# A change to a kernel

A Trainium2 kernel in raw Bass. Each change is traced through the code before it is run; then its result is given, and at the end why.

## The inputs

From the reference program:

~~~python
D_MODEL = 1024
BATCH = 1
SEQ = 128
DEPTH = 2
DEC_BATCH = 1
DEC_SEQ = 256
PAST_LEN = 128
GRID_W = 64
N_RG = (DEPTH + 1) // 2
N_GLA = DEPTH // 2
N_ADA = 6
EPS = 1e-6
D_RNN = D_MODEL
CONV_W = 4
CONV_LEFT = 2
RG_BLOCKS = 16
RG_BW = D_RNN // RG_BLOCKS
RG_C = 8.0
GLA_HEADS = 4
GLA_DK = D_MODEL // 2 // GLA_HEADS
GLA_DV = D_MODEL // GLA_HEADS
GLA_QK = GLA_HEADS * GLA_DK
GLA_V = GLA_HEADS * GLA_DV
GLA_RANK = 16
GLA_TAU = 16.0
GLA_CHUNK = 64
GLA_IN = 2 * GLA_QK + 2 * GLA_V + 2 * GLA_RANK
PEER_HEADS = 8
PEER_NKEYS = 128
PEER_N = PEER_NKEYS * PEER_NKEYS
PEER_DKEY = 256
PEER_HALF = PEER_DKEY // 2
PEER_TOPK = 16
PEER_BLOCK = 128
kernel_name = 'hybrid_rglru_gla_peer_diffusion_step'
~~~

The reference program's inputs, by name, type and shape:

~~~text
x_prompt: float32 [1, 128, 1024]
x_sample: float32 [1, 256, 1024]
state_rglru: float32 [1, 1, 2, 1024]
state_gla: float32 [1, 1, 2, 4, 128, 256]
c: float32 [1, 1024]
c_ctx: float32 [1024]
norm1_g: float32 [2, 1024]
norm2_g: float32 [2, 1024]
ada_w: float32 [2, 1024, 6144]
ada_b: float32 [2, 6144]
peer_wq: float32 [2, 1024, 2048]
peer_k1: float32 [2, 8, 128, 128]
peer_k2: float32 [2, 8, 128, 128]
peer_u: float32 [2, 16384, 1024]
peer_v: float32 [2, 16384, 1024]
rg_w_in: float32 [1, 1024, 2048]
rg_conv_w: float32 [1, 4, 1024]
rg_conv_b: float32 [1, 1024]
rg_wa: float32 [1, 2, 16, 64, 64]
rg_ba: float32 [1, 2, 1024]
rg_wi: float32 [1, 2, 16, 64, 64]
rg_bi: float32 [1, 2, 1024]
rg_lambda: float32 [1, 2, 1024]
rg_w_out: float32 [1, 1024, 1024]
gla_w_in: float32 [1, 1024, 3104]
gla_w_alpha: float32 [1, 2, 16, 512]
gla_b_alpha: float32 [1, 2, 512]
gla_norm_g: float32 [1, 1024]
gla_w_out: float32 [1, 1024, 1024]
final_norm_g: float32 [1024]
~~~

## The kernel

This version passes the check below. Parts that the changes do not touch are left out, as marked.

~~~python
from contextlib import ExitStack
import concourse.bass as bass
from concourse import mybir
P = 128
D = 1024
C = D // P
TP, TS = 128, 256
T = TP + TS
NT = T // P
DEPTH = 2
NMOD = 6
GRID_W = 64
# ... lines 13 to 21 left out
CH = 64
# ... lines 23 to 25 left out
PH, NK, TOPK = 8, 128, 16
NEXP = NK * NK
NB = NT * PH
RS, DS = 10, 8
HALF = P // 2
PARTS = [range(4 * i, 4 * i + 4) for i in range(4)]
NBLK = DEPTH * NB
# ... lines 33 to 57 left out
TURN = [SLOT[:k].count(SLOT[k]) for k in range(len(SEQ))]
BEFORE = [max([i for i in range(k) if SLOT[i] == SLOT[k]], default=None) for k in range(len(SEQ))]
LAST_IN = {slot: max(k for k in range(_more) if SLOT[k] == slot) for slot in (SLABS, SLABS + 1)}
WIDTH, TILES, FIRST = (TP, TS), (1, 2), (0, 1)
CHUNKS = ((((0,), (1,)), 2), (((0, 1, 2), (3, 2, 1)), 4))
BASE = (4 * PH, 4 * NB)
ITEMS = ([("wq0", h) for h in range(PH)] + [("gla0", j) for j in range(16)] + [("wq1", h) for h in range(PH)]
         + [("gla1", j) for j in range(16)] + [("wq2", h) for h in range(PH)])
ITEM_AT = {item: m for m, item in enumerate(ITEMS)}
# ... lines 67 to 73 stand in the diff
    at = {slot: [] for slot in range(1, 30)}
    at[1], at[3] = ["ss2"], ["z"]
    at[4], at[5] = ["la0", "la1", "la2", "la3"], ["la4", "la5", "la6", "la7"]
    for i, slot in enumerate(QK_SLOTS):
# ... lines 78 to 81 left out
    at[12] = ["kt3"] * s + at[12]
    at[12] += [f"att{i}" for i in range(TILES[s])]
# ... lines 84 to 86 left out
    at[14] = u[1] + two["g"][0]
    at[15] = two["o"][0] + two["g"][1]
    at[16] = u[2] + ["oss0"]
    at[17] = two["o"][1] + u[3]
    at[18] = ["oss1"] + two["g"][2] + two["o"][2]
    at[19] = two["g"][3] + two["o"][3] + ["oss2"]
    at[20] = ["oss3"]
# ... lines 94 to 103 stand in the diff
             "att_ev": 1, "u_mm": 16, "gla_state": 16, "o_mm": 8, "o_ev": 16, "oss_mm": 4, "o_sd": 4, "o_rstd": 4,
             "g_mm": 8, "g_ev": 8, "og_ready": 4, "out_mm": 8, "out_ev": 8, "rt_mm": 2, "rt_ev": 2}
def use_kind(name):
    return name.rstrip("0123456789.")
def done_after(s, n):
    kind = use_kind(USES[s][n])
    count = sum(use_kind(name) == kind for name in USES[s][:n + 1])
    return DONE_BY[kind], (2 * count if kind == "o" else count) + s * BY_PROMPT[DONE_BY[kind]]
IN_TWOS = ("la", "u", "g", "o", "out")
USES = [psum_uses(s) for s in range(2)]
# ... lines 114 to 126 left out
ROOMS = [rooms(s) for s in range(2)]
# ... lines 128 to 136 left out
        self.eng, self.sem, self.n = eng, sem, 0
# ... lines 138 to 145 left out
def build(nc, x_t, pos_t, vecs, ident_d, mask_d, iota_d, keys_t, ada_w, peer_wq, peer_uv, rg_w_in,
          rg_wa, rg_wi, rg_w_out, gla_w_in, gla_w_z, w_alpha, state_gla, gla_w_out, y_t, st_rg, st_gla):
    ctx = ExitStack()
    with ctx:
# ... lines 150 to 152 left out
        def sem(name):
            if name not in sems:
                sems[name] = ctx.enter_context(nc.semaphore(name))
            return sems[name]
# ... lines 157 to 161 left out
        keys = sb("keys", [P, 2 * PH * NK])
        vec = sb("vec", [P, V_END])
        ident = sb("ident", [P, P])
        ident2 = sb("ident2", [P, HALF])
        ones = sb("ones", [P, P])
        zrow = sb("zrow", [1, P])
        iota16 = sb("iota16", [P, TOPK])
        cond = sb("cond", [P, C, 2])
        mods_of = [sb(f"mods{i}", [P, NMOD * C, 2]) for i in range(DEPTH)]
        gs_of = [sb(f"gs{i}", [P, 2, C, 2]) for i in range(DEPTH)]
# ... lines 172 to 201 left out
        score = [slabs[:, 0:2 * PH * NK].rearrange("p (h f t k) -> p h f t k", h=PH, f=2, t=1),
                 slabs[:, 2 * PH * NK:6 * PH * NK].rearrange("p (h f t k) -> p h f t k", h=PH, f=2, t=2)]
# ... lines 204 to 210 left out
        hseg = [cols(area[:, 0:C * TP], TP), cols(area[:, C * TP:C * T], TS)]
        zT = [gap[0:2 * RANK, 0:n] for n in WIDTH]
        wz = gap[:, 256:512].rearrange("p (c n) -> p c n", c=C)
        xtok_of = [xtok[:, 0:D], xtok[:, D:3 * D]]
        wal = [xtok_of[0][0:2 * RANK, :], area[0:2 * RANK, 0:D]]
        s_room, p_room = slabs[:, 2 * PH * NK:6 * PH * NK], slabs[:, 0:2 * PH * NK]
        la = [area[:, C * TP:C * TP + 1024], xtok_of[1]]
# ... lines 218 to 223 left out
        kst_tok = [xtok_of[0].rearrange("p (d t f) -> p d t f", d=2, t=1),
# ... lines 225 to 236 left out
        cand, cand2 = small[:, 512:512 + TOPK * TOPK], sb("cand2", [P, TOPK * TOPK])
        v12 = sb("v12", [P, 2, TOPK])
        i12u = sb("i12u", [P, 2, TOPK], U32)
        i12 = sb("i12", [P, 2, TOPK])
        posu = sb("posu", [P, TOPK], U32)
        abu = sb("abu", [P, 2, TOPK], U32)
        ab = sb("ab", [P, 2, TOPK])
        onehot = small[:, 0:2 * TOPK * TOPK]
        e12 = sb("e12", [P, 2, TOPK])
        sc = [sb(f"sc{i}", [P, TOPK]) for i in range(4)]
# ... lines 247 to 249 left out
        ex = [sb(f"ex{i}", [P, TOPK]) for i in range(4)]
        idx = [sb(f"idx{i}", [P, TOPK], U32) for i in range(4)]
        dots = [sb(f"dots{i}", [P, TOPK]) for i in range(NT)]
        gelu = [sb(f"gelu{i}", [P, TOPK]) for i in range(NT)]
        wts = [sb(f"wts{i}", [P, TOPK]) for i in range(NT)]
        psum = ctx.enter_context(nc.psum_tensor("psum", [P, 8 * 512], F32))
        bank = [psum[:, i * 512:(i + 1) * 512] for i in range(8)]
        acc = [psum[:, i * D:(i + 1) * D] for i in range(2)]
        SUMS = {0: bank[4], 1: bank[4], 2: bank[0]}
        def use_bank(s, name):
            b, _, o = ROOMS[s][0][USE_AT[s][name]]
            return bank[b][:, o:512]
# ... lines 262 to 264 left out
        vec_in, const_in, x_in, pos_in, bd_in, mask_in = (
            sem(n) for n in ("vec_in", "const_in", "x_in", "pos_in", "bd_in", "mask_in"))
        keys_in, w_in = sem("keys_in"), [sem(f"w_in{i}") for i in range(2)]
        SEG = [(0, TP), (TP, T)]
# ... lines 269 to 275 stand in the diff
            layer, rest = divmod(b, NB)
            t, h = divmod(rest, PH)
            return layer, t, h
        block = ctx.enter_context(nc.Block())
        @block.sync
        def _(sp):
# ... lines 282 to 288 left out
            def stream(first, end):
                for k in range(first, end):
# ... lines 291 to 296 left out
            def wait_item(m):
# ... lines 298 to 301 left out
                elif j < 4:
                    sp.wait_ge(sem("qk_mm"), 2 * j + 2 + s * BY_PROMPT["qk_mm"])
                elif j < 8:
                    sp.wait_ge(sem("v_mm"), TILES[s] * (j - 3) + s * BY_PROMPT["v_mm"])
                elif j < 12:
                    sp.wait_ge(sem("g_mm"), 2 * (j - 8) + 2 + s * BY_PROMPT["g_mm"])
                else:
                    sp.wait_ge(sem("out_mm"), 2 * (j - 12) + 2 + s * BY_PROMPT["out_mm"])
# ... lines 310 to 314 left out
            for m, (kind, j) in enumerate(ITEMS):
                if m == 1:
                    sp.wait_ge(sem("rg_out_mm"), C)
                elif m >= 2:
# ... lines 319 to 327 left out
                elif kind in ("wq1", "wq2") and j == 1:
# ... lines 329 to 337 left out
        def _(pool):
            pool.memset(area[:, 0:4 * C * P], 0.0).then_inc(sem("bd_zero"), 1)
            pool.memset(ones[:, :], 1.0).then_inc(sem("ones_set"), 1)
            pool.memset(zrow[:, :], 0.0).then_inc(sem("ones_set"), 1)
            rows_of = peer_uv.rearrange("l n d -> (l n) d")
            pool.wait_ge(sem("h_ready"), 32)
            for b in range(NBLK):
                pool.wait_ge(sem("idx_ready"), b + 1)
                rows = idx[b % 4]
                for j in range(TOPK):
                    n = b * TOPK + j
# ... lines 349 to 354 left out
        def _(act):
# ... lines 356 to 363 left out
            act.dma_start(ident[:, :], ident_d).then_inc(const_in, 16)
# ... lines 365 to 374 left out
            def rows(group):
# ... lines 376 to 378 left out
                act.activation(ada_rows, bank[5 + group % 3], ACT.Copy).then_inc(sem("ada_rows"), 1)
# ... lines 380 to 430 left out
            def query(h, half, t0=0):
                act.wait_ge(sem("q_mm0"), 2 * h + half + 1)
                act.activation(qT[half][:, t0 * P:T], bank[6 + half][:, t0 * P:T], ACT.Copy).then_inc(sem("q_ev0"), 1)
# ... lines 434 to 444 left out
            def tile_sum(k):
                act.wait_ge(row_free, PH * (k + 1) * TOPK)
                act.wait_ge(sem("tile_mm"), k)
                if k in (0, NT):
                    act.wait_ge(sem("q_ev0" if k == 0 else "og_ready"), 2 * PH if k == 0 else 2 * HEADS)
                for i in range(2):
                    act.activation(total[:, i, :], acc[i], ACT.Copy).then_inc(sem("acc_ev"), 1)
            def gla(s):
                n, at, g0 = WIDTH[s], BASE[s], USE_AT[s]
                def gs(name):
                    return sem(name)
                def past(name):
                    return s * BY_PROMPT[name]
                def norm_squares(i):
                    for c in range(C):
                        if i == 3:
                            yield at + 23 + c // 2
                            act.wait_ge(gs("out_ev"), c + 1 + past("out_ev"))
# ... lines 463 to 468 left out
                def modulate_part(i):
                    part = i - 2
                    for c in range(C):
                        if c % 2 == 0:
                            act.wait_ge(gs("gxn_ready"), 4 * part + c // 2 + 1 + past("gxn_ready"))
                        act.activation(hseg[s][:, c, :], hseg[s][:, c, :], ACT.Identity,
                                       scale=gs_of[1][:, part, c, s:s + 1],
                                       bias=mods_of[1][:, 3 * part * C + c, s:s + 1]).then_inc(gs("gh_ready"), 1)
# ... lines 477 to 489 left out
                def initial(h):
                    if h < 2:
                        act.wait_ge(gs("kt_mm"), 2 * TILES[s] + past("kt_mm"))
                        if h == 0:
                            act.wait_ge(gs("att_mm"), TILES[s] + past("att_mm"))
# ... lines 495 to 498 left out
                def final(h):
                    act.wait_ge(gs("gla_state"), 4 * (h + 1) + past("gla_state"))
                    for d in range(2):
                        act.dma_start(st_gla[d, h], state[0][h % 2][:, d, 1, :]).then_inc(sem(f"st_gla_out{h % 2}"), 16)
                def gate(h):
                    for i in range(2):
# ... lines 505 to 507 left out
                        act.activation(silu_g[s][h % 2][:, i, :], use_bank(s, f"g{h}.{i}")[:, 0:n], ACT.Silu
                                       ).then_inc(gs("g_ev"), 1)
                def output(h):
                    for i in range(2):
# ... lines 512 to 514 left out
                        act.activation(osq[s][i], use_bank(s, f"o{h}.{i}")[:, 0:n], ACT.Square).then_inc(gs("o_ev"), 1)
                        act.activation(oT[s][:, 2 * h + i, :], use_bank(s, f"o{h}.{i}")[:, 0:n], ACT.Copy
                                       ).then_inc(gs("o_ev"), 1)
                def head_deviation(h):
# ... lines 519 to 521 left out
                    act.activation(sd[:, 0:n], use_bank(s, f"oss{h}")[:, 0:n], ACT.Sqrt, scale=1.0 / DV,
                                   bias=vec[:, V_EPS:V_EPS + 1]).then_inc(gs("o_sd"), 1)
                yield at + 1
                act.wait_ge(sem("added"), (1, 3)[s])
                if s:
                    act.wait_ge(sem("s_mm1"), 2 * PH)
# ... lines 528 to 537 left out
                act.activation(zT[s], use_bank(s, "z")[0:2 * RANK, 0:n], ACT.Copy).then_inc(gs("z_ev"), 1)
# ... lines 539 to 563 left out
                for d in range(2):
                    last = CH - 1 if d == 0 else 0
                    act.activation(gdec[:, d * HEADS * nc_:(d + 1) * HEADS * nc_],
                                   bc[s][:, d * HEADS * n:(d + 1) * HEADS * n].rearrange("p (n i) -> p n i", i=CH)[:, :, last],
# ... lines 568 to 571 left out
                for slot in range(9, 15):
                    yield at + slot
                    while done < HEADS * TILES[s] and V_SLOTS[s][done] < slot:
                        v_copy(done)
                        done += 1
                    if slot in (12, 13):
                        for i in ((0, 1, 2), (3,))[slot - 12] if s else ((0, 1), ())[slot - 12]:
                            act.wait_ge(gs("kt_mm"), i + 1 + past("kt_mm"))
                            act.activation(kst_tok[s][:, i // TILES[s], i % TILES[s], :], use_bank(s, f"kt{i}"), ACT.Copy
# ... lines 581 to 612 left out
                output(3)
                yield at + 21
                head_deviation(3)
                yield from norm_squares(3)
# ... lines 617 to 636 stand in the diff
                                       bank[6 + half][:, 0:n].rearrange("p (t k) -> p t k", k=NK), ACT.Copy
                                       ).then_inc(sem("s_ev" + q), 1)
            def beside():
                for s in range(2):
                    yield from gla(s)
                    yield from late_queries(s)
            def peer():
# ... lines 644 to 646 left out
                for g in range(6):
                    act.wait_ge(sem("xt_mm"), g + 1)
                    act.activation(xtok[:, g * 512:(g + 1) * 512], bank[4 + g % 2], ACT.Copy).then_inc(sem("xt_ev"), 1)
# ... lines 650 to 658 left out
                for b in range(NBLK):
                    r = b % NT
                    for i, part in enumerate(PARTS):
                        p = slice(part[0], part[-1] + 1)
                        step = len(PARTS) * b + i
# ... lines 664 to 669 stand in the diff
                            if n >= DS:
                                act.wait_ge(row_free, n - DS + 1)
                            act.activation(diag[j % DS][:, :], ident2[:, :], ACT.Copy,
                                           scale=wts[r][:, j:j + 1]).then_inc(sem("diag_ready"), 1)
                        if i in (1, 2) and b + 2 < PH:
                            query(b + 2, i - 1)
                        elif i == 3 and b + 2 < PH:
# ... lines 677 to 684 stand in the diff
                tile_sum(DEPTH * NT - 1)
            squares(0)
            deviation(0)
            rows(0)
            modulate(0)
            act.wait_ge(sem("xpad_zero"), 1)
            for n in range(C):
                act.wait_ge(sem("rg_in_mm"), n + 1)
                act.activation(xpad[:, n, PAD_L:PAD_L + TP], bank[n % 4][:, 0:TP], ACT.Copy)
                act.activation(xpad[:, n, S0 + PAD_L:S0 + PAD_L + TS], bank[n % 4][:, TP:T], ACT.Copy
                               ).then_inc(sem("rg_in_ev"), 1)
            rows(1)
            for d in range(2):
                if d == 1:
                    rows(2)
                for kind, dst, col in ((0, g_a[d], V_BA), (1, g_i[d], V_BI)):
                    for c in range(C):
                        n = (2 * d + kind) * C + c
                        act.wait_ge(sem("rg_gate_mm"), n + 1)
                        act.activation(dst[:, c, :], bank[n % 4][:, 0:WX], ACT.Sigmoid,
# ... lines 705 to 720 left out
            for n in range(C):
                act.wait_ge(sem("rg_in_mm"), C + n + 1)
                act.activation(gate_br[:, n, :], bank[n % 4][:, 0:T], ACT.Gelu_apprx_tanh
# ... lines 724 to 733 left out
        def _(pe):
# ... lines 735 to 737 left out
            def ada_slabs(n):
                nonlocal ada_at
                for four in range(ada_at, ada_at + n, 4):
                    group = four // 8
                    out = bank[5 + group % 3]
                    if four % 8 == 0:
                        if group >= 3:
                            pe.wait_ge(sem("ada_rows"), group - 2)
                        pe.matmul(out, zrow[0:1, :], zrow[0:1, 0:1].to_broadcast([1, 512]), start=True, stop=True,
                                  skip_group_check=True)
                    o = four // SLABS % 2 * SW
                    for c in range(C):
                        for a in range(four, four + 4):
# ... lines 751 to 753 left out
                            mm = pe.matmul(out[32 * s:32 * s + 2, o:o + SW], cond[:, c, :], slab[SLOT[k]][:, c, :],
                                           start=False, stop=(c == C - 1), skip_group_check=True)
# ... lines 756 to 758 left out
            def ada_columns(group):
# ... lines 760 to 765 left out
                for i in range(4):
                    mm = pe.transpose(bank[4][:, i * P:(i + 1) * P], ada_rows[:, i * P:(i + 1) * P], ident[:, :])
# ... lines 768 to 786 left out
            def routing():
                for g in range(6):
                    if g >= 2:
                        pe.wait_ge(sem("xt_ev"), g - 1)
                    for i in range(4):
                        mm = pe.transpose(bank[4 + g % 2][:, i * P:(i + 1) * P],
                                          hP[:, (g % 2) * 4 + i, (g // 2) * P:(g // 2 + 1) * P], ident[:, :])
# ... lines 794 to 798 left out
            def gla(s):
                n, at, nt = WIDTH[s], BASE[s], TILES[s]
                steps, ends = CHUNKS[s]
                taken = 0
                def gs(name):
                    return sem(name)
                def past(name):
                    return s * BY_PROMPT[name]
                def take(name):
                    nonlocal taken
                    assert USES[s][taken] == name, (name, USES[s][taken])
                    for user in ROOMS[s][1][taken]:
                        said, count = done_after(s, user)
                        pe.wait_ge(sem(said), count)
                    taken += 1
                    return use_bank(s, name)
                def sum_squares(i):
                    out = take(f"ss{i}")
                    for c in range(C):
                        pe.wait_ge(gs("gsq_ready"), C * (i - 2) + c + 1 + past("gsq_ready"))
                        mm = pe.matmul(out[:, 0:n], ones[:, :], hseg[s][:, c, :], start=(c == 0), stop=(c == C - 1))
                    mm.then_inc(gs("gss_ready"), 1)
                def columns(name, i, item, rhs, signal):
                    out, slab_ = take(name), wait_item(f"gla{s}", item)
# ... lines 823 to 826 left out
                def q_and_k(i):
                    columns(f"qk{i}", i, i // 2, hseg[s], gs("qk_mm"))
                def decay(i):
                    if i == 0:
                        pe.wait_ge(gs("z_ev"), 1 + past("z_ev"))
                    pe.matmul(take(f"la{i}")[:, 0:n], wal[s][:, i * P:(i + 1) * P], zT[s], start=True, stop=True
                              ).then_inc(gs("la_mm"), 1)
                def values(i):
                    h, t = divmod(i, nt)
                    out, slab_ = take(f"v{i}"), wait_item(f"gla{s}", 4 + h)
                    for c in range(C):
                        mm = pe.matmul(out[:, 0:SW], hseg[s][:, c, t * P:(t + 1) * P], slab_[:, c, :],
                                       start=(c == 0), stop=(c == C - 1))
                    mm.then_inc(gs("v_mm"), 1)
                def turn_keys(i):
                    d, t = divmod(i, nt)
                    out = take(f"kt{i}")
                    pe.wait_ge(gs("kst_ready"), d + 1 + past("kst_ready"))
                    for h in range(HEADS):
                        o = (d * HEADS + h) * n + t * P
                        mm = pe.transpose(out[:, h * P:(h + 1) * P], labs[s][:, o:o + P], ident[:, :])
                    mm.then_inc(gs("kt_mm"), 1)
                def attention(t):
                    out = take(f"att{t}")
# ... lines 851 to 859 left out
                def updates(h):
                    i = 0
                    if h == 0:
                        pe.wait_ge(gs("kt_ev"), 2 * nt + past("kt_ev"))
                    pe.wait_ge(gs("v_ev"), nt * (h + 1) + past("v_ev"))
                    order = (((0, 1), (1, 0)), ((0, 1, 2), (3, 2, 1)))[s]
                    for d in range(2):
                        for k in order[d]:
# ... lines 868 to 870 left out
                            pe.matmul(take(f"u{h}.{i}")[:, 0:DV], kst_tok[s][r:r + CH, d, k // 2, h * P:(h + 1) * P],
# ... lines 872 to 874 left out
                def gate(h):
                    for i in range(2):
                        columns(f"g{h}.{i}", i, 8 + h, hseg[s], gs("g_mm"))
                def outputs(h):
                    pe.wait_ge(gs("gla_state"), n_updates(s) * (h + 1) + past("gla_state"))
                    pe.wait_ge(gs("att_ev"), nt + past("att_ev"))
# ... lines 881 to 883 left out
                    for v2 in range(2):
                        out = take(f"o{h}.{v2}")
                        vs = slice(v2 * P, (v2 + 1) * P)
                        for t in range(nt):
                            terms = [(t * P, P, vtok[s][:, t, h * DV + v2 * P:h * DV + (v2 + 1) * P], att2[s][t][:, h, :])]
                            for k in (2 * t, 2 * t + 1):
                                for d in range(2):
# ... lines 891 to 893 left out
                                    elif k != d:
                                        terms.append((k * CH, CH, st[:, d, 0, vs], la[s][:, o:o + CH]))
                            for i, (o, width, l, r) in enumerate(terms):
                                mm = pe.matmul(out[:, o:o + width], l, r, start=(i == 0),
                                               stop=(i == len(terms) - 1), skip_group_check=True)
                        mm.then_inc(gs("o_mm"), 1)
                def head_norm(h):
                    out = take(f"oss{h}")
                    pe.wait_ge(gs("o_ev"), 4 * h + 3 + past("o_ev"))
# ... lines 903 to 914 stand in the diff
                sum_squares(2)
                yield at + 3
                pe.wait_ge(sem("wz_in"), 32 * (s + 1))
                pe.wait_ge(gs("gh_ready"), C + past("gh_ready"))
                out = take("z")
                for c in range(C):
                    mm = pe.matmul(out[0:2 * RANK, 0:n], wz[:, c, :], hseg[s][:, c, :], start=(c == 0), stop=(c == C - 1))
                mm.then_inc(gs("z_mm"), 1)
                q_done = v_done = 0
                for slot in range(3, 14):
# ... lines 925 to 933 left out
                    while v_done < HEADS * nt and V_SLOTS[s][v_done] == slot:
# ... lines 935 to 939 left out
                    if slot == 12:
                        for t in range(nt):
# ... lines 942 to 965 left out
                for i in range(C):
                    yield at + 22 + i // 2
                    pe.wait_ge(gs("og_ready"), HEADS + past("og_ready"))
# ... lines 969 to 987 stand in the diff
                        pe.wait_ge(sem("s_ev" + q), 2 * h)
                    slab_ = wait_item("wq" + q, h)
                    for half in range(2):
                        for c in range(C):
# ... lines 992 to 997 stand in the diff
                        o = (2 * h + half) * NK
                        for t in range(TILES[s]):
# ... lines 1000 to 1005 stand in the diff
                    yield from late_queries(s)
            def peer():
                def first_tile(h):
                    slab_ = wait_item("wq0", h)
                    for half in range(2):
                        for c in range(C):
                            if h == 0:
                                pe.wait_ge(sem("h_ready"), 16 + c + 1)
                            mm = pe.matmul(bank[6 - 2 * h + half][:, 0:P], slab_[:, c, half * P:(half + 1) * P],
                                           hP[:, c, 0:P], start=(c == 0), stop=(c == C - 1))
                        mm.then_inc(sem("first_q_mm"), 1)
                def first_scores(h):
                    for half in range(2):
                        pe.wait_ge(sem("first_q_ev"), 2 * h + half + 1)
                        o = (2 * h + half) * NK
                        pe.matmul(bank[6 - 2 * h + half][:, 0:P], qT[half][:, h * P:(h + 1) * P], keys[:, o:o + NK],
                                  start=True, stop=True).then_inc(sem("first_s_mm"), 1)
                def queries(h, half, chunks=range(C), t0=0):
# ... lines 1024 to 1027 left out
                    for c in chunks:
                        mm = pe.matmul(bank[6 + half][:, t0 * P:T], slab_[:, c, half * P:(half + 1) * P],
# ... lines 1030 to 1032 left out
                def scores(h, half, t0=0):
                    pe.wait_ge(sem("q_ev0"), 2 * h + half + 1)
                    o = (2 * h + half) * NK
                    for t in range(t0, NT):
# ... lines 1037 to 1070 stand in the diff
                            mm = pe.matmul(bank[4 + c // 4][:, o:o + HALF], total[:, i, c * P:(c + 1) * P], ident2[:, :],
                                           start=True, stop=True, skip_group_check=True)
                    mm.then_inc(sem("tile_mm"), 1)
                pe.wait_ge(sem("sd_ready"), 2)
# ... lines 1075 to 1085 left out
                for h in range(2):
                    if h:
                        for half in range(2):
                            queries(1, half, t0=1)
# ... lines 1090 to 1096 stand in the diff
                    for j in (4 * i, 4 * i + 2):
                        pair(b * TOPK + j)
                        if b + 2 < PH:
                            if j < 8:
# ... lines 1101 to 1109 stand in the diff
            pe.wait_ge(sem("cond_ready"), 1)
            ada_slabs(4)
            for c in range(C):
                square_sum(0, c)
            ada_slabs(4)
            ada_columns(0)
            for n in range(C):
                if n >= 4:
                    pe.wait_ge(sem("rg_in_ev"), n - 3)
                project("rg_in", n, bank[n % 4][:, 0:T], hT, sem("rg_in_mm"),
# ... lines 1120 to 1123 left out
            for n in range(4 * C):
# ... lines 1125 to 1131 left out
                pe.matmul(bank[n % 4][:, 0:WX], bd[:, n // C, c, :], xr[:, c, :], start=True, stop=True
# ... lines 1133 to 1137 left out
            for n in range(C, 2 * C):
# ... lines 1139 to 1142 left out
                project("rg_in", n, bank[n % 4][:, 0:T], hT, sem("rg_in_mm"))
# ... lines 1144 to 1148 left out
            for n in range(C):
# ... lines 1150 to 1153 left out
                project("rg_out", n, bank[n % 4][:, 0:T], gate_br, sem("rg_out_mm"),
# ... lines 1155 to 1163 left out
        def _(dve):
# ... lines 1165 to 1185 left out
            def modulation(group):
# ... lines 1187 to 1189 left out
                for i in range(2):
                    m = group % 3 * 2 + i
                    b = vec[:, V_ADAB + layer * 48 + m * C:V_ADAB + layer * 48 + (m + 1) * C]
                    src = bank[4][:, i * SW:(i + 1) * SW].rearrange("p (f s x) -> p s f x", f=2, s=4)[:, :, :, 0:2]
                    ins = dve.tensor_tensor(mods[:, m * C:(m + 1) * C, :].rearrange("p (s f) x -> p s f x", f=2), src,
                                            b.rearrange("p (s f) -> p s f", f=2).unsqueeze(3).to_broadcast([P, 4, 2, 2]),
                                            ALU.add)
                ins.then_inc(sem("ada_mod"), 1)
                if group % 3 != 1:
# ... lines 1199 to 1201 left out
                    g = vec[:, col + layer * C:col + (layer + 1) * C].unsqueeze(2).to_broadcast([P, C, 2])
# ... lines 1203 to 1205 left out
            def norm(n):
# ... lines 1207 to 1211 left out
                for a, b, c, width in pieces:
                    if c == 0:
                        link(dve.reciprocal(rstd[:, a:b], sd[:, a:b]))
                    dve.tensor_tensor((xn, xn1)[n][:, c:c + width, a:b], xT[:, c:c + width, a:b],
                                      rstd[:, a:b].unsqueeze(1).to_broadcast([P, width, b - a]), ALU.mult
                                      ).then_inc(sem("xn_ready"), 1)
            def top16(two):
# ... lines 1219 to 1227 left out
                for m, (vals, room, v, i) in zip(second, two):
                    link.need(m)
                    last = link.mark(dve.max_index(i[:, 8:16], v[:, 8:16], room))
                return last
            def row_tops(b):
                layer, t, h = placed(b)
                s = min(t, 1)
                if layer == 0 and b >= 2:
                    dve.wait_ge(sem("s_ev0"), 2 * (min(b, PH - 1) + 1))
# ... lines 1237 to 1240 left out
            def choose(b):
# ... lines 1242 to 1260 left out
                if b >= 4:
                    dve.wait_ge(row_free, (b - 3) * TOPK)
# ... lines 1263 to 1276 left out
            def gla(s):
                n, at, nt = WIDTH[s], BASE[s], TILES[s]
# ... lines 1279 to 1281 left out
                def gs(name):
                    return sem(name)
                def past(name):
                    return s * BY_PROMPT[name]
# ... lines 1286 to 1309 left out
                def states(h):
# ... lines 1311 to 1320 left out
                    for d in range(2):
                        for i, k in enumerate(order[d]):
# ... lines 1323 to 1332 left out
                            ins.then_inc(gs("gla_state"), 1)
                            n_u += 1
                            dve.wait_ge(gs("gla_state"), n_u + past("gla_state"))
                def gated(h):
                    dve.wait_ge(gs("o_ev"), 4 * (h + 1) + past("o_ev"))
                    dve.wait_ge(gs("g_ev"), 2 * (h + 1) + past("g_ev"))
                    dve.wait_ge(gs("o_sd"), h + 1 + past("o_sd"))
# ... lines 1340 to 1364 left out
                for d in range(2):
                    b3 = bc[s][:, parts[d]].rearrange("p (n i) -> p n i", i=CH)
                    last = CH - 1 if d == 0 else 0
                    dve.tensor_tensor(labs[s][:, parts[d]].rearrange("p (n i) -> p n i", i=CH),
                                      b3[:, :, last:last + 1].to_broadcast([P, half // CH, CH]), b3, ALU.subtract
# ... lines 1370 to 1384 left out
                for t in range(nt):
                    link(dve.memset(att2[s][t], 0.0))
                yield at + 13
                for t in range(nt):
# ... lines 1389 to 1405 left out
                for c in range(C):
                    yield at + 23 + c // 2
                    dve.wait_ge(gs("out_mm"), (c | 1) + 1 + past("out_mm"))
                    out, gate = use_bank(s, f"out{c}")[:, 0:n], mods_of[1][:, 2 * C + c, s:s + 1]
# ... lines 1410 to 1413 left out
                    dve.scalar_tensor_tensor(x, out, gate, x, ALU.mult, ALU.add).then_inc(gs("out_ev"), 1)
                yield at + 28
                seg_norm(3)
            def beside():
                yield BASE[0] + 1
# ... lines 1419 to 1427 left out
            def peer():
                def dot(n):
                    b, j = divmod(n, TOPK)
                    layer, t, h = placed(b)
                    r = b % NT
                    if j == 0 and layer == 1 and h == 0 and t < 2:
                        dve.wait_ge(sem("rt_ev"), 2 * TILES[t] + t * BY_PROMPT["rt_ev"])
# ... lines 1435 to 1440 left out
                def weigh(step):
                    b, i = divmod(step, len(PARTS))
                    q, r = b % 4, b % NT
                    p = slice(4 * i, 4 * i + 4)
                    dve.wait_ge(sem("gelu_ready"), step + 1)
                    dve.tensor_tensor(wts[r][:, p], gelu[r][:, p], ex[q][:, p], ALU.mult).then_inc(sem("w_ready"), 1)
                slots = Slots(beside())
                def finish(step):
                    weigh(step)
                    at = divmod(step, len(PARTS))
                    if at in SELECT:
                        if at[1] == 3:
                            row_tops(SELECT[at])
                        choose(SELECT[at])
                    slots.run(step)
# ... lines 1456 to 1458 left out
                    choose(h)
                dve.wait_ge(sem("xt_ev"), 6)
                held = None
                for step in range(NSLOT):
                    b, i = divmod(step, len(PARTS))
                    q = b % 4
                    for k in range(4):
                        dot(4 * step + k)
                        if k == 0 and held is not None:
                            finish(held)
                        if k == 2 and (b, i) in SELECT and i < 3:
                            row_tops(SELECT[b, i])
                    if i == 0:
                        dve.wait_ge(sem("exp_ready"), b + 1)
                        link(dve.reciprocal(rz[q][:, :], esum[q][:, :]))
                        if b >= 3:
                            dve.wait_ge(sem("diag_ready"), (b - 2) * TOPK)
                        link(dve.tensor_scalar(ex[q][:, :], ex[q][:, :], rz[q][:, 0:1], None, ALU.mult))
                    held = step
                    if (b, i) in SELECT and i == 3 or step == NSLOT - 1:
                        finish(step)
                        held = None
                add_tile(DEPTH * NT - 1)
            dve.wait_ge(const_in, 32)
            dve.tensor_tensor(ident2[:, :], ident[:, 0:HALF], ident[:, HALF:P], ALU.add).then_inc(sem("ident2_set"), 1)
# ... lines 1484 to 1528 left out
            for c in range(C):
# ... lines 1530 to 1532 left out
                for s_, (a, b) in enumerate(SEG):
                    ins = dve.scalar_tensor_tensor(xT[:, c, a:b], bank[c % 4][:, a:b], mods_of[0][:, 2 * C + c, s_:s_ + 1],
# ... lines 1535 to 1543 left out
def kernel(**inputs):
# ... lines 1545 to 1579 left out
    keys = np.ascontiguousarray(keys.transpose(4, 0, 1, 2, 3).reshape(P, DEPTH, 2 * PH * NK))
# ... lines 1581 to 1612 left out
~~~

## The check

Each version is built for the chip and then run in the instruction-level simulator with its race detector on. The run must end, and the outputs must be finite and agree with the reference within bounds. A version can fail by a data race, a semaphore race, a deadlock, NaN or inf, wrong values, a read of memory that it has not written, or a refusal by the build. The simulator fills memory that was never written with NaN and refuses most reads of bytes that still belong to an earlier tile.

## Change 1, to the kernel above

~~~diff
--- before.py
+++ after.py
@@ -67,7 +67,9 @@
 V_SLOTS = ((8, 9, 10, 11), (8, 9, 9, 10, 10, 11, 12, 13))
 QK_SLOTS = (3, 4, 5, 6, 6, 7, 7, 8)
 def query_slot(s, h):
-    return BASE[s] + (32 if s == 0 else 28 + (h == 0)) + 3 * h
+    if s == 0:
+        return BASE[s] + 32 + 3 * h
+    return BASE[s] + (28 + 2 * h if h < 2 else 32 + 3 * (h - 2))
 def n_updates(s):
     return 6 if s else 4
 def psum_uses(s):
@@ -94,10 +96,9 @@
     for n in range(C):
         at[22 + n // 2].append(f"out{n}")
     at[27] = ["ss3"]
-    at[29] = [f"rt{i}" for i in range(2 * TILES[s])]
     return [name for slot in sorted(at) for name in at[slot]]
 DONE_BY = {"ss": "gsd_ready", "z": "z_ev", "la": "la_ev", "qk": "qk_ev", "v": "v_ev", "kt": "kt_ev", "att": "att_ev",
-           "u": "gla_state", "o": "o_ev", "g": "g_ev", "oss": "o_sd", "out": "out_ev", "rt": "rt_ev"}
+           "u": "gla_state", "o": "o_ev", "g": "g_ev", "oss": "o_sd", "out": "out_ev"}
 BY_PROMPT = {"gsq_ready": 16, "gss_ready": 2, "gsd_ready": 2, "gxn_ready": 8, "gh_ready": 16, "qk_mm": 8, "qk_ev": 8,
              "la_mm": 8, "la_ev": 8, "la_ln": 1, "z_mm": 1, "z_ev": 1, "bc_ready": 2, "dd_ready": 2, "gla_e": 5,
              "kst_ready": 2, "kin_ready": 2, "qin_ready": 2, "v_mm": 4, "v_ev": 4, "kt_mm": 2, "kt_ev": 2, "att_mm": 1,
@@ -269,7 +270,7 @@
         SELECT = {(b, 1): b + 1 for b in list(range(1, PH)) + list(range(NB + PH + 2, NB + 2 * PH))}
         SELECT.update({(b, 1): b + 2 for b in list(range(PH, NB + PH - 2)) + list(range(NB + 2 * PH, NBLK - 2))})
         SELECT.update({(PH - 1, 2): PH + 1, (NB + 2 * PH - 1, 2): NB + 2 * PH + 1,
-                       (NB + PH - 1, 3): NB + PH, (NB + PH, 2): NB + PH + 1, (NB + PH + 1, 1): NB + PH + 2})
+                       (NB + PH - 1, 2): NB + PH, (NB + PH, 1): NB + PH + 1, (NB + PH + 1, 1): NB + PH + 2})
         def chosen(b):
             return [SELECT[b, i] for i in range(4) if (b, i) in SELECT]
         def placed(b):
@@ -617,20 +618,30 @@
                 yield at + 28
                 norm_rest(3)
                 modulate_part(3)
-                yield at + 30
-                for i in range(2 * TILES[s]):
-                    act.wait_ge(gs("rt_mm"), i + 1 + past("rt_mm"))
-                    act.activation(xtok_of[s][:, i * 512:(i + 1) * 512], use_bank(s, f"rt{i}"), ACT.Copy
-                                   ).then_inc(gs("rt_ev"), 1)
+                if s == 0:
+                    yield at + 30
+                    tokens_copy(s, 0)
+                    tokens_copy(s, 1)
+            def tokens_copy(s, i):
+                act.wait_ge(sem("rt_mm"), i + 1 + s * BY_PROMPT["rt_mm"])
+                act.activation(xtok_of[s][:, i * 512:(i + 1) * 512], bank[4 + i % 2], ACT.Copy).then_inc(sem("rt_ev"), 1)
             def late_queries(s):
                 n, q = WIDTH[s], str(s + 1)
                 for h in range(PH):
                     start = query_slot(s, h)
+                    if s and h == 1:
+                        yield start
+                        tokens_copy(s, 0)
+                        tokens_copy(s, 1)
                     yield start + 1
                     for half in range(2):
                         act.wait_ge(sem("q_mm" + q), 2 * h + half + 1)
                         act.activation(qT[half][:, 0:n], bank[6 + half][:, 0:n], ACT.Copy).then_inc(sem("q_ev" + q), 1)
-                    yield start + 2
+                    if s and h == 1:
+                        tokens_copy(s, 2)
+                        tokens_copy(s, 3)
+                    if h or not s:
+                        yield start + 2
                     for half in range(2):
                         act.wait_ge(sem("s_mm" + q), 2 * h + half + 1)
                         act.activation(score[s][:, h, half, :, :],
@@ -664,6 +675,8 @@
                         act.wait_ge(sem("dots_ready"), step + 1)
                         act.activation(gelu[r][:, p], dots[r][:, p], ACT.Gelu_apprx_tanh
                                        ).then_inc(sem("gelu_ready"), 1)
+                        if step % 32 == 0 and step:
+                            tile_sum(step // 32 - 1)
                         act.wait_ge(sem("w_ready"), step + 1)
                         for j in part:
                             n = b * TOPK + j
@@ -677,8 +690,6 @@
                             scores(b + 2, 0)
                         elif i == 0 and 0 < b and b + 1 < PH:
                             scores(b + 1, 1)
-                        if step % 32 == 0 and step:
-                            tile_sum(step // 32 - 1)
                         slots.run(step)
                     for n in chosen(b):
                         exps(n)
@@ -903,12 +914,6 @@
                     for i in range(2):
                         mm = pe.matmul(out[:, 0:n], ones[:, :], osq[s][i], start=(i == 0), stop=(i == 1))
                     mm.then_inc(gs("oss_mm"), 1)
-                def turn_tokens(i):
-                    t, half = divmod(i, 2)
-                    out = take(f"rt{i}")
-                    for k in range(4):
-                        mm = pe.transpose(out[:, k * P:(k + 1) * P], hseg[s][:, half * 4 + k, t * P:(t + 1) * P], ident[:, :])
-                    mm.then_inc(gs("rt_mm"), 1)
                 yield at + 1
                 pe.wait_ge(sem("added"), (1, 3)[s])
                 pe.wait_ge(sem("s_ev0" if s == 0 else "s_ev1"), 2 * PH)
@@ -969,19 +974,32 @@
                     columns(f"out{i}", i, 12 + i // 2, oT[s], gs("out_mm"))
                 yield at + 27
                 sum_squares(3)
-                yield at + 29
-                pe.wait_ge(gs("gh_ready"), 2 * C + past("gh_ready"))
-                for i in range(2 * nt):
-                    turn_tokens(i)
+                if s == 0:
+                    yield at + 29
+                    pe.wait_ge(gs("gh_ready"), 2 * C + past("gh_ready"))
+                    turn_tokens(s, 0)
+                    turn_tokens(s, 1)
+            def banks_free(s):
+                for last in ROOMS[s][2]:
+                    said, count = done_after(s, last)
+                    pe.wait_ge(sem(said), count)
+            def turn_tokens(s, i):
+                t, half = divmod(i, 2)
+                if i == 0:
+                    banks_free(s)
+                elif i >= 2:
+                    pe.wait_ge(sem("rt_ev"), i - 1 + s * BY_PROMPT["rt_ev"])
+                for k in range(4):
+                    mm = pe.transpose(bank[4 + i % 2][:, k * P:(k + 1) * P], hseg[s][:, half * 4 + k, t * P:(t + 1) * P],
+                                      ident[:, :])
+                mm.then_inc(sem("rt_mm"), 1)
             def late_queries(s):
                 n, q = WIDTH[s], str(s + 1)
                 for h in range(PH):
                     start = query_slot(s, h)
                     yield start
                     if h == 0:
-                        for last in ROOMS[s][2]:
-                            said, count = done_after(s, last)
-                            pe.wait_ge(sem(said), count)
+                        banks_free(s)
                         pe.wait_ge(keys_in, 16 * (s + 2))
                         pe.wait_ge(sem("gh_ready"), 2 * C + s * BY_PROMPT["gh_ready"])
                     else:
@@ -992,6 +1010,9 @@
                             mm = pe.matmul(bank[6 + half][:, 0:n], slab_[:, c, half * P:(half + 1) * P], hseg[s][:, c, :],
                                            start=(c == 0), stop=(c == C - 1))
                         mm.then_inc(sem("q_mm" + q), 1)
+                    if s and h == 1:
+                        turn_tokens(s, 2)
+                        turn_tokens(s, 3)
                     yield start + 1
                     for half in range(2):
                         pe.wait_ge(sem("q_ev" + q), 2 * h + half + 1)
@@ -1000,6 +1021,9 @@
                             mm = pe.matmul(bank[6 + half][:, t * P:(t + 1) * P], qT[half][:, t * P:(t + 1) * P],
                                            keys[:, o:o + NK], start=True, stop=True)
                         mm.then_inc(sem("s_mm" + q), 1)
+                    if s and h == 0:
+                        turn_tokens(s, 0)
+                        turn_tokens(s, 1)
             def beside():
                 for s in range(2):
                     yield from gla(s)
@@ -1037,34 +1061,30 @@
                         mm = pe.matmul(bank[6 + half][:, t * P:(t + 1) * P], qT[half][:, t * P:(t + 1) * P],
                                        keys[:, o:o + NK], start=True, stop=True)
                     mm.then_inc(sem("s_mm0"), 1)
-                def clear():
-                    for i in range(4):
-                        pe.matmul(bank[i], zrow[0:1, :], zrow[0:1, 0:1].to_broadcast([1, 512]), start=True, stop=True,
-                                  skip_group_check=True)
                 def pair(n):
                     for k in (0, 1):
                         pe.wait_ge(row_in[(n + k) % RS], 16 * ((n + k) // RS + 1))
                     pe.wait_ge(sem("diag_ready"), n + 2)
+                    first = n % (PH * TOPK) == 0
+                    if first and n:
+                        pe.wait_ge(sem("acc_ev"), 2 * (n // (PH * TOPK)))
                     for half in range(2):
                         for k, i in ((0, 0), (0, 1), (1, 0), (1, 1)):
                             a, o = HALF * i, HALF * (i ^ k)
                             mm = pe.matmul(acc[i][o:o + HALF, half * 512:(half + 1) * 512],
                                            diag[(n + k) % DS][a:a + HALF, :],
                                            row[(n + k) % RS][a:a + HALF, D + half * 512:D + (half + 1) * 512],
-                                           start=False, stop=True, skip_group_check=True)
+                                           start=first, stop=True, skip_group_check=True)
                             if half == 1 and i == 1:
                                 mm.then_inc(row_free, 1)
                 def turn(k):
                     pe.wait_ge(sem("acc_ev"), 2 * (k + 1))
-                    if k < DEPTH * NT - 1:
-                        clear()
                     if k > 0:
                         pe.wait_ge(sem("added"), k)
                     if k in (1, 3):
                         s = k // 2
-                        for last in ROOMS[s][2]:
-                            said, count = done_after(s, last)
-                            pe.wait_ge(sem(said), count)
+                        banks_free(s)
+                        pe.wait_ge(sem("rt_ev"), 2 * TILES[s] + s * BY_PROMPT["rt_ev"])
                     for c in range(C):
                         for i in range(2):
                             o = (c % 4) * P + HALF * i
@@ -1090,7 +1110,6 @@
                     for half in range(2):
                         scores(h, half, 1)
                 pe.wait_ge(sem("xt_ev"), 6)
-                clear()
                 slots = Slots(beside())
                 for step in range(NSLOT):
                     b, i = divmod(step, len(PARTS))
@@ -1101,9 +1120,10 @@
                                 queries(b + 2, j // 4, range(j % 4 * 2, j % 4 * 2 + 4))
                             elif j in (10, 14):
                                 scores(b + 2, j // 12)
-                    if step % 32 == 31:
-                        turn(step // 32)
+                    if step % 32 == 0 and step:
+                        turn(step // 32 - 1)
                     slots.run(step)
+                turn(DEPTH * NT - 1)
                 for c in range(C):
                     square_sum(2, c)
             pe.wait_ge(sem("ones_set"), 2)
~~~

### Trace

1. The diff, in order.
 - `query_slot(1, h)`: new slots for the late queries of s=1 (banks 6, 7).
 - `psum_uses` and `DONE_BY` lose the `rt` uses.
 - `SELECT`: `(31, 3): 32` becomes `(31, 2): 32`, and `(32, 2): 33` becomes `(32, 1): 33`.
 - ACT: `rt` copies move to `tokens_copy` on `bank[4 + i % 2]`. For s=1 they run inside `late_queries`, and one yield goes for s=1, h=0.
 - ACT: `tile_sum` moves ahead of the `w_ready` wait.
 - PE: `turn_tokens` and `banks_free` are hoisted out. For s=1 they run in `late_queries`.
 - PE: `clear()` goes. The first pair of a tile uses `start=first` and waits on `acc_ev`.
 - PE: `turn(k)` moves from step 32k+31 to step 32k+32, after that step's pairs, with a new `rt_ev` wait for k = 1, 3. The last turn follows the loop.

2. Does `start=first` replace `clear()` exactly? For n=0, each half issues four matmuls: (k,i)=(0,0) writes `acc[0][0:64]`, (0,1) `acc[1][64:128]`, (1,0) `acc[0][64:128]`, (1,1) `acc[1][0:64]`. Each covers a full 512-column bank on two quadrants, and the eight regions are distinct. The Trainium skill's PSUM page says the flag clears the bank on the quadrants written, so no start here clears another's bits. n=2 accumulates, and n=128 starts again. Every element is overwritten once per tile.

3. Can n=128 overwrite sums still being read? `pe.wait_ge(sem("acc_ev"), 2 * (n // (PH * TOPK)))` gives 2 at n=128, 4 at 256 and 10 at 640. Each `tile_sum` increments it twice through ACT copies of both accumulators. That wait orders the overwrite.

4. Does moving `tile_sum` close a cycle with that wait? ACT step 32 waits `row_free` 128. PE's 64 pairs through step 31 give 2 each, which is 128. ACT then waits `w_ready` 33 and builds diag 128..131, and PE pairs 128 and 130 follow. `turn(0)` follows them and gives `tile_mm` 1. `tile_sum(1)` at step 64 needs 1. At k=3, step 128, `tile_mm` 3 comes from `turn(2)` at PE step 96. No cycle in these counts.

5. `turn(1)` at step 64 waits `rt_ev` 2. PE transposes the tokens in slot 32+29=61, and ACT copies them in slot 62. The count is there before step 64.

6. The slots of s=1: `query_slot(1,0)`=96+28=124, `query_slot(1,1)`=126, `query_slot(1,2)`=128.
 - PE slot 124: queries h=0.
 - PE slot 125: scores h=0, then `turn_tokens(1, 0)` and `(1, 1)`.
 - PE slot 126: queries h=1, then tokens 2 and 3, waiting `rt_ev` 3 and 4.
 - PE slot 127: scores h=1.
 - ACT slot 125: q copies and score copies h=0.
 - ACT slot 126: tokens copies 0, 1, so `rt_ev` reaches 4.
 - ACT slot 127: q copies h=1, then `tokens_copy(s, 2)` and `tokens_copy(s, 3)`, so `rt_ev` reaches 6.
 - ACT slot 128: score copies h=1.
 PE slot 126 needs only ACT slot 126, so this exchange alone runs.

7. Is block 32's selection fed in time? `row_tops(32)` now runs at DVE step 126, k=2. Its scores come from ACT slot 125. ACT step 125 needs `w_ready` 126, given by `finish(125)` after `dot(504)`, earlier in the same DVE step. The exact wait is in left-out lines, but the producers do not depend on DVE beyond that point.

8. Who reads the copied tokens? In DVE `dot(n)`: `if j == 0 and layer == 1 and h == 0 and t < 2: dve.wait_ge(sem("rt_ev"), 2 * TILES[t] + t * BY_PROMPT["rt_ev"])`. For n=384, b=24, t=0, it waits 2, long met. For n=512, b=32: divmod(32, 24)=(1, 8), so t=1, h=0, and the wait is 4+2=6.

9. What must precede the sixth `rt_ev`? It comes from ACT slot 127. ACT step 127 reaches `slots.run(step)` only after `act.wait_ge(sem("w_ready"), step + 1)`, that is 128. The only printed increment of `w_ready` is in `weigh`, once per step, so 128 needs `weigh(127)`, called by `finish(127)`.

10. When does DVE call `finish(127)`? At step 127, (b, i)=(31, 3). It finishes at once only on `if (b, i) in SELECT and i == 3 or step == NSLOT - 1`. The old table held (31, 3), so the old code weighed step 127 before block 32. The new table holds (31, 2) instead. The ranges supply only i=1 keys, and the other special keys are (7,2), (39,2), (32,1) and (33,1). So `held = 127` stays. At step 128 the loop first calls `dot(4 * step + k)` = `dot(512)`, and only then `if k == 0 and held is not None: finish(held)`.

11. The cycle: DVE waits in `dot(512)` for `rt_ev` ≥ 6 with the count at 4. ACT waits in step 127 for `w_ready` ≥ 128 with the count at 127. PE waits for diag 508 onward from that ACT step. Could another engine supply either? `rt_ev` is incremented only in `tokens_copy`, and `w_ready` only in `weigh`. The `Slots` class is in left-out lines. With slot numbers taken as the step after which they run, as `slots.run(step)` and the yields are paired on all three engines, copies 2 and 3 cannot run in step 126. Even the queue depth does not help, since both waits sit in their engines' own program order.

12. Remaining places: `turn(3)` at PE step 128 also waits `rt_ev` 6, behind the same stall. Banks 4 and 5 for s=1 tokens are guarded by `banks_free(1)` and by the `rt_ev` waits for i ≥ 2. `turn(3)` writes them only after `rt_ev` 6. No race shows there.

13. Weighing: the PSUM start change and the moved turns hold. Dropping (31, 3) from `SELECT` while moving the last two token copies to slot 127 closes a wait cycle between DVE and ACT, independent of timing. The forecast is a hang at step 128. The remaining doubt is the unseen slot runner.

Verdict before the run: it deadlocks (chance of passing: 5 in 100).

### Result

The version deadlocked.

~~~text
DeadlockException: Deadlock detected!
simulate(): machine quiescent with 37 timeline(s) still parked — deadlock:
  Core 0: ACT waits for DVE, DVE waits for ACT.
  Core 0: ACT is stuck at I-5718 (EventSemaphore, just before kernel.py:685): w_ready (Sem180) is 127 and must be >= 128. DVE I-17249 (TensorTensor, kernel.py:1466) would add 1, but comes 2 instructions after I-17246, where DVE is stuck; 64 more instructions would add to it.
  Core 0: DVE is stuck at I-17246 (EventSemaphore, just before kernel.py:1456): rt_ev (Sem213) is 4 and must be >= 6. ACT I-5731 (Activation, kern
~~~

## Trying a fix

Steps 9 to 11 found this: `w_ready` 127 of 128 stops ACT, and `rt_ev` 4 of 6 stops DVE in `dot(512)`; the message is cut at ACT I-5731. Step 127 needs an immediate `finish`; this keeps block 32's earlier selection.

~~~diff
--- before.py
+++ after.py
@@ -1496,5 +1496,5 @@
                         link(dve.tensor_scalar(ex[q][:, :], ex[q][:, :], rz[q][:, 0:1], None, ALU.mult))
                     held = step
-                    if (b, i) in SELECT and i == 3 or step == NSLOT - 1:
+                    if (b, i) in SELECT and i == 3 or step in (len(PARTS) * (NB + PH) - 1, NSLOT - 1):
                         finish(step)
                         held = None
~~~

4 * (24 + 8) - 1 is 127, so `weigh(127)` precedes `dot(512)`. ACT then reaches slot 127 and copies tokens 2 and 3, giving `rt_ev` 6. `choose(32)` already ran in `finish(126)`. Block 33 needs score copies from ACT slot 128, released by `finish(128)` before its `row_tops`. The risk is a later fault in left-out waits or in the moved turns 3 to 5, which the hang hid; the printed counts show none. Chance of passing: 85 in 100.

The patched version passed the check.

The patched version passed the check; it was not run on a chip. The patch cures the wait cycle: with `finish(127)` inside step 127, `weigh(127)` and ACT's slot 127 no longer stand behind `dot(512)`. It keeps block 32's selection at (31, 2). It gives up the deferral of one `finish` past the next step's first dot. Putting the key (31, 3) back in place of (31, 2) would also force that `finish`, but it would give up the earlier selection; it was not run.

## Why change 1 failed

Two waits deadlock when each precedes, on its own engine's stream, the increment that the other needs. The order is read from the code; the Trainium skill's architecture page gives each engine its own instruction stream, synchronised only through semaphores. Before the change, the key `(NB + PH - 1, 3)` made DVE finish step 127 at once, although `finish` was deferred at every other step but the last, and the last two token copies ran in ACT slot 126, which needs only `w_ready` 127. A chip would hang too (not run).

The trace in hindsight. Step 10 decided it, with steps 8, 9 and 11 supplying the two waits. Steps 6 and 11 took slot timing from the yields, since the `Slots` class is left out; the reported counts agree with that reading. Step 7 left the exact waits of `row_tops(32)` open, and the result settles only that DVE got past them. The accumulator restart in steps 2 and 3 and the guards of banks 4 and 5 in step 12 are supported by the simulator pass of the patched version, which settles nothing about the chip.

To carry over. When a table entry that also forces deferred work to finish is moved, or a producer is moved to a later slot, check that each deferred increment is still issued before any wait on the same engine whose producer needs that increment.
